# A change to a kernel

A Trainium2 kernel in Tile. Each change is traced through the code before it is run; then its result is given, and at the end why.

## The inputs

From the reference program:

~~~python
D_MODEL = 1024
BATCH = 1
SEQ = 1024
DEPTH = 1
FOX_HEADS = 8
FOX_DIM = 64
FOX_W = FOX_HEADS * FOX_DIM
DSA_HEADS = 8
DSA_DIM = 64
DSA_W = DSA_HEADS * DSA_DIM
IDX_HEADS = 8
IDX_DIM = 64
TOPK_MAX = 256
D_FF = 2816
QB = 128
ALPHA = (2.0 * DEPTH) ** 0.25
BETA = (8.0 * DEPTH) ** -0.25
LN_EPS = 1e-5
NEG_INF = -1e30
IDX_SCALE = (IDX_HEADS ** -0.5) * (IDX_DIM ** -0.5)
IN_WIDTHS = (FOX_W, FOX_W, FOX_W, FOX_HEADS,
             DSA_W, DSA_W, DSA_W, IDX_HEADS * IDX_DIM, IDX_DIM, IDX_HEADS,
             D_MODEL, D_MODEL)
IN_SCALES = (1.0, 1.0, BETA, 1.0,
             1.0, 1.0, BETA, 1.0, 1.0, 1.0,
             1.0, 1.0)
N_IN = sum(IN_WIDTHS)
kernel_name = "fox_dsa_gated_hybrid_deepnorm"
_drawn_inputs = setup_inputs
def setup_inputs(seed: int = 0) -> dict:
    key = jax.random.key(seed)
    keys = jax.random.split(key, 32)
    f32 = jnp.float32
    def nrm(k, shape, fan_in, scale=1.0):
        return jax.random.normal(k, shape, f32) * (scale * fan_in ** -0.5)
    x = jax.random.normal(keys[0], (BATCH, SEQ, D_MODEL), f32)
    in_keys = jax.random.split(keys[1], len(IN_WIDTHS))
    w_in = jnp.concatenate(
        [nrm(kk, (DEPTH, D_MODEL, w), D_MODEL, s)
         for kk, w, s in zip(in_keys, IN_WIDTHS, IN_SCALES)], axis=-1)
    b_forget = jax.random.uniform(keys[2], (DEPTH, FOX_HEADS), f32, 1.0, 6.0)
    w_branch_a = nrm(keys[3], (DEPTH, FOX_W, D_MODEL), FOX_W)
    w_branch_b = nrm(keys[4], (DEPTH, DSA_W, D_MODEL), DSA_W)
    w_out = nrm(keys[5], (DEPTH, D_MODEL, D_MODEL), D_MODEL, BETA)
    ln1_g = 1.0 + 0.02 * jax.random.normal(keys[6], (DEPTH, D_MODEL), f32)
    ln1_b = 0.02 * jax.random.normal(keys[7], (DEPTH, D_MODEL), f32)
    w_ffn_in = nrm(keys[8], (DEPTH, D_MODEL, 2 * D_FF), D_MODEL, BETA)
    w_ffn_out = nrm(keys[9], (DEPTH, D_FF, D_MODEL), D_FF, BETA)
    ln2_g = 1.0 + 0.02 * jax.random.normal(keys[10], (DEPTH, D_MODEL), f32)
    ln2_b = 0.02 * jax.random.normal(keys[11], (DEPTH, D_MODEL), f32)
    return {"x": x, "w_in": w_in, "b_forget": b_forget,
            "w_branch_a": w_branch_a, "w_branch_b": w_branch_b, "w_out": w_out,
            "ln1_g": ln1_g, "ln1_b": ln1_b,
            "w_ffn_in": w_ffn_in, "w_ffn_out": w_ffn_out,
            "ln2_g": ln2_g, "ln2_b": ln2_b}
def setup_inputs(seed=0):
    import zlib
    import numpy as np
    out = dict(_drawn_inputs(seed))
    spreads = {}
    factors = {'ln1_g': 2.732, 'ln1_b': 2.854, 'ln2_g': 2.926, 'ln2_b': 2.83}
    for name, (base, spread) in spreads.items():
        noise = np.random.default_rng([zlib.crc32(name.encode()), seed]).standard_normal(out[name].shape)
        drawn = base * np.exp(spread * noise) if base else spread * noise
        out[name] = __import__('jax').numpy.asarray(drawn.astype(out[name].dtype))
    for name, factor in factors.items():
        out[name] = (out[name] * factor).astype(out[name].dtype)
    return out
~~~

## The kernel

This version passes the check below.

~~~python
from contextlib import ExitStack
from itertools import chain
import concourse.bass as bass
import concourse.tile as tile
from concourse import mybir
from concourse._compat import with_exitstack
F32 = mybir.dt.float32
F32R = mybir.dt.float32r
BF = mybir.dt.bfloat16
I32 = mybir.dt.int32
AF = mybir.ActivationFunctionType
OP = mybir.AluOpType
AX = mybir.AxisListType
PS = bass.MemoryType.PSUM
DR = bass.MemoryType.DRAM
L = 1024
D = 1024
KT = 8
H = 8
NB = 8
FC = 22
ALPHA = 2.0 ** 0.25
LN_EPS = 1e-5
NEG = -1e30
SENT = -3e38
BIG = 2.0 ** 100
TOPK = 256
IDXT = 7
LAG = 2
W = (1, 1, 1, 1)
PW = 512
BIS = ((7, 6, 5),)
IDX_SCALE = (8 ** -0.5) * (64 ** -0.5)
NMM, NT = 2, 2
AHEAD, LASTC, HURRY = 3, 8, 100
NG = (1, 1, 2, 2, 2, 2, 2, 4)
ORDER = (3, 0, 2, 1)
PHB, PLB = 3, 3
A1 = (1, 2, 2, 2)
VD, LEAD, KSEL = 4, 5, 31
C_FQ, C_FK, C_FV, C_DQ, C_DK, C_DV, C_IQ, C_GA, C_GB, C_MISC = 0, 4, 8, 12, 16, 20, 24, 28, 36, 44
@with_exitstack
def trunk_kernel(ctx: ExitStack, tc: tile.TileContext, xT, xn, wt, wbr, wout, wfi, wfo,
                 lnp, bf, alq, alk, out):
    nc = tc.nc
    te, dve, act, pool, sp = nc.tensor, nc.vector, nc.scalar, nc.gpsimd, nc.sync
    def open_pool(name, bufs=1, **kw):
        s = ExitStack()
        p = s.enter_context(tc.tile_pool(name=name, bufs=bufs, reuse_waits="tile", **kw))
        return p, s
    cst, _c = open_pool("cst")
    ctx.enter_context(_c)
    dram, _d = open_pool("dram", space=DR)
    ctx.enter_context(_d)
    wp, _w = open_pool("wp")
    ctx.enter_context(_w)
    xm, _x = open_pool("xm")
    def f(ap):
        return ap.bitcast(F32)
    jp = wp.tile([128, 128], I32, name="jp", tag="wraw", bufs=2)
    pool.iota(jp, pattern=[[1, 128]], base=0, channel_multiplier=-1)
    identf = cst.tile([128, 128], F32, name="identf")
    dve.tensor_scalar(identf, jp, 0.0, None, op0=OP.is_equal)
    identb = cst.tile([128, 128], BF, name="identb")
    dve.tensor_copy(identb, identf)
    cmask = cst.tile([128, 128], BF, name="cmask")
    dve.tensor_scalar(cmask, jp, 0.0, NEG, op0=OP.is_gt, op1=OP.mult)
    sgn = cst.tile([128, 6, 8], F32, name="sgn")
    wab = cst.tile([128, 6, 8], F32, name="wab")
    epsb = cst.tile([128, 1], F32, name="epsb")
    dve.memset(epsb, LN_EPS)
    def load_w(src, hi=None, lo=None):
        raw = wp.tile([128, 1024], F32, name="wraw", tag="wraw", bufs=2)
        sp.dma_start(raw, src)
        if hi is None:
            hi = wp.tile([128, 1024], F32R, name="whi", tag="whi", bufs=2)
            lo = wp.tile([128, 1024], F32R, name="wlo", tag="wlo", bufs=2)
        act.activation(hi, raw, AF.Copy)
        pool.tensor_tensor(lo, raw, f(hi), op=OP.subtract)
        return hi, lo
    def mm3(ps, terms, first=True, last=True):
        n = len(terms)
        for i, (ah, al, bh, bl) in enumerate(terms):
            te.matmul(ps, ah, bh, start=(first and i == 0), stop=False)
            te.matmul(ps, al, bh, start=False, stop=False)
            te.matmul(ps, ah, bl, start=False, stop=(last and i == n - 1))
    XH, XL = [], []
    for h in range(2):
        XH.append(xm.tile([128, KT, 512], F32R, name=f"xh{h}", tag="x", bufs=4))
        XL.append(xm.tile([128, KT, 512], F32R, name=f"xl{h}", tag="x", bufs=4))
    def proj_half(ps, w, half, m=128, c0=0, n=512):
        hi, lo = w
        mm3(ps, [(hi[:, k * 128:k * 128 + m], lo[:, k * 128:k * 128 + m],
                  XH[half][:, k, c0:c0 + n], XL[half][:, k, c0:c0 + n]) for k in range(KT)])
    psA, _psA = open_pool("psA", space=PS)
    def ps_mm():
        return psA.tile([128, 512], F32, name="mm", tag="mm", bufs=NMM)
    def ps_s(nch):
        return psA.tile([128, nch, 512], F32, name="S", tag=f"S{nch}", bufs=1)
    odr = [dram.tile([4, 128, L], F32, name=f"odr{b}") for b in range(2)]
    gdr = [dram.tile([8, 128, L], F32, name=f"gdr{b}") for b in range(2)]
    fbd = dram.tile([H, 8, L], F32, name="fbd")
    ald = dram.tile([H, 2, L], F32, name="ald")
    alkd = dram.tile([2, L], F32, name="alkd")
    ydr = [dram.tile([128, D], F32, name=f"ydr{t}") for t in range(NB)]
    PAIRS = FC // 2
    abd = [[dram.tile([128, 2, 512], F32, name=f"abd{p}_{j}") for j in range(PAIRS)] for p in range(8)]
    mk, _mk = open_pool("mk")
    SM = {i: mk.tile([128, 128 * (i + 1)], F32, name=f"sm{i}") for i in range(2, 8)}
    stk, _stk = open_pool("stk")
    idx, _idx = open_pool("idx")
    def load_raw(src):
        raw = wp.tile([128, 1024], F32, name="wraw", tag="wraw", bufs=2)
        sp.dma_start(raw, src)
        return raw
    def split_w(raw, eng):
        hi = wp.tile([128, 1024], F32R, name="whi", tag="whi", bufs=2)
        lo = wp.tile([128, 1024], F32R, name="wlo", tag="wlo", bufs=2)
        act.activation(hi, raw, AF.Copy)
        eng.tensor_tensor(lo, raw, f(hi), op=OP.subtract)
        return hi, lo
    rawm = load_raw(wt[C_MISC])
    for h in range(2):
        for k in range(KT):
            xr = idx.tile([128, 512], F32, name="xr", tag=("t4", "r")[k % 2], bufs=(4, 3)[k % 2])
            sp.dma_start(xr, xT[k][:, h * 512:h * 512 + 512])
            act.activation(XH[h][:, k, :], xr, AF.Copy)
            dve.tensor_tensor(XL[h][:, k, :], xr, f(XH[h][:, k, :]), op=OP.subtract)
            if h == 0 and k == 0:
                whm, wlm = split_w(rawm, dve)
        if h == 0:
            raw0 = load_raw(wt[C_IQ])
    ik1 = idx.tile([128, L], F32R, name="ik1")
    ik2 = idx.tile([128, L], F32R, name="ik2")
    iwT = idx.tile([8, L], F32, name="iwT", tag="t4", bufs=4)
    bft = cst.tile([128, 1], F32, name="bft")
    sp.dma_start(bft[32:40], bf)
    z = idx.tile([128, L], F32, name="z", tag="t4", bufs=4)
    for h in range(2):
        s = slice(h * 512, h * 512 + 512)
        ps = ps_mm()
        proj_half(ps, (whm, wlm), h)
        act.activation(ik1[64:128, s], ps[64:128], AF.Copy)
        dve.tensor_tensor(ik2[64:128, s], ps[64:128], f(ik1[64:128, s]), op=OP.subtract)
        act.activation(iwT[0:8, s], ps[0:8], AF.Copy, scale=IDX_SCALE)
        dve.tensor_scalar(z[32:40, s], ps[32:40], bft[32:40], None, op0=OP.add)
    sp.dma_start(f(ik1[0:64]), f(ik1[64:128]))
    sp.dma_start(f(ik2[0:64]), f(ik2[64:128]))
    pw = psA.tile([128, 6, 8], F32, name="pw", tag="T", bufs=NT)
    for b in range(6):
        te.transpose(pw[:, b, :], iwT[0:8, (b + 2) * 128:(b + 3) * 128], identf[0:8, 0:8])
    act.activation(wab, pw, AF.Abs)
    act.activation(sgn, pw, AF.Sign)
    R = slice(32, 40)
    def t4(name):
        return idx.tile([128, L], F32, name=name, tag="t4", bufs=4)
    e = t4("e")
    act.activation(e[R], z[R], AF.Abs)
    act.activation(e[R], e[R], AF.Exp, scale=-1.0)
    u = t4("u")
    dve.tensor_scalar(u[R], e[R], 1.0, None, op0=OP.add)
    ln = t4("ln")
    act.activation(ln[R], u[R], AF.Ln)
    dve.scalar_tensor_tensor(e[R], u[R], 1.0, e[R], op0=OP.subtract, op1=OP.subtract)
    act.activation(u[R], ln[R], AF.Exp, scale=-1.0)
    dve.tensor_tensor(e[R], e[R], u[R], op=OP.mult)
    dve.tensor_tensor(ln[R], ln[R], e[R], op=OP.subtract)
    dve.scalar_tensor_tensor(z[R], z[R], 0.0, ln[R], op0=OP.min, op1=OP.subtract)
    one = idx.tile([128, 128], F32, name="one")
    dve.memset(one, 1.0)
    cs = e
    for b in range(NB):
        s = slice(b * 128, b * 128 + 128)
        dve.tensor_tensor_scan(cs[R, s], one[R], z[R, s], 0.0, op0=OP.mult, op1=OP.add)
    tot = cst.tile([128, NB], F32, name="tot")
    off = cst.tile([128, NB], F32, name="off")
    dve.tensor_copy(tot[R], cs[R].rearrange("p (b t) -> p b t", b=NB)[:, :, 127])
    dve.tensor_tensor_scan(off[R], one[R, :NB], tot[R], 0.0, op0=OP.mult, op1=OP.add)
    dve.tensor_tensor(off[R], off[R], tot[R], op=OP.subtract)
    dve.tensor_tensor(cs[R].rearrange("p (b t) -> p b t", b=NB),
                      cs[R].rearrange("p (b t) -> p b t", b=NB),
                      off[R][:, :, None].to_broadcast([8, NB, 128]), op=OP.add)
    rr = [idx.tile([128, L], F32R, name=f"rr{i}", tag="t4", bufs=4) for i in range(2)]
    act.activation(rr[0][R], cs[R], AF.Copy)
    dve.tensor_tensor(rr[1][R], cs[R], f(rr[0][R]), op=OP.subtract)
    sp.dma_start(fbd[:, 0, :], f(rr[0][R]))
    sp.dma_start(fbd[:, 1, :], f(rr[1][R]))
    r2 = [idx.tile([128, L], F32R, name=f"r2{i}", tag="t4", bufs=4) for i in range(2)]
    for i in range(2):
        act.activation(r2[i][R], f(rr[i][R]), AF.Copy, scale=-1.0)
        sp.dma_start(fbd[:, 6 + i, :], f(r2[i][R]))
    on = idx.tile([128, L], F32R, name="on", tag="t4", bufs=4)
    act.activation(on[R], cs[R], AF.Copy, scale=0.0, bias=1.0)
    for r in (2, 3, 4, 5):
        sp.dma_start(fbd[:, r, :], f(on[R]))
    ar = idx.tile([128, L], F32, name="ar", tag="t4", bufs=4)
    sp.dma_start(ar[0:16], alq)
    sp.dma_start(ar[32:34], alk)
    arr = idx.tile([128, L], F32R, name="arr", tag="t4", bufs=4)
    act.activation(arr[0:16], ar[0:16], AF.Copy)
    act.activation(arr[32:34], ar[32:34], AF.Copy)
    sp.dma_start(ald.rearrange("h r t -> (h r) t"), f(arr[0:16]))
    sp.dma_start(alkd, f(arr[32:34]))
    for c in range(4):
        w = split_w(raw0, pool) if c == 0 else load_w(wt[C_IQ + c])
        iq = [idx.tile([128, 768], F32R, name="iq", tag="iq", bufs=4) for _ in range(2)]
        for q, (half, c0, n, d0) in enumerate(((0, 256, 256, 0), (1, 0, 512, 256))):
            ps = ps_mm()
            proj_half(ps[:, :n], w, half, c0=c0, n=n)
            for a in range(2):
                src = ps[a * 64:a * 64 + 64, :n]
                t = iq[a][:, d0:d0 + n]
                act.activation(t[0:64], src, AF.Copy)
                dve.tensor_tensor(t[64:128], src, f(t[0:64]), op=OP.subtract)
        for a in range(2):
            h = 2 * c + a
            for i in range(2, 8):
                n = 128 * (i + 1)
                nch = 1 if n <= 512 else 2
                m = n // nch
                if nch == 1 and i == 2:
                    S = [psA.tile([128, 512], F32, name="S", tag="O", bufs=1)]
                elif i == IDXT:
                    S = [psA.tile([128, 512], F32, name="S", tag="T", bufs=NT) for _ in range(2)]
                else:
                    S = [ps_s(nch)]
                lq = iq[a][:, (i - 2) * 128:(i - 1) * 128]
                r = idx.tile([128, L], F32, name="r", tag="r", bufs=3)
                rv = r[:, :n].rearrange("p (a b) -> p a b", a=nch)
                for x in range(nch):
                    o = S[x][:, :m] if len(S) == nch == 2 else (S[0][:, x, :m] if nch == 2 or i == 3 else S[0][:, :m])
                    te.matmul(o, lq, ik1[:, x * m:x * m + m], start=True, stop=False)
                    te.matmul(o, lq, ik2[:, x * m:x * m + m], start=False, stop=True)
                    if len(S) == nch:
                        act.activation(rv[:, x], o, AF.Relu, scale=wab[:, i - 2, h:h + 1])
                if len(S) < nch:
                    act.activation(rv, S[0][:, :, :m], AF.Relu, scale=wab[:, i - 2, h:h + 1])
                if h == 0:
                    dve.tensor_scalar(SM[i], r[:, :n], sgn[:, i - 2, h:h + 1], None, op0=OP.mult)
                else:
                    dve.scalar_tensor_tensor(SM[i], r[:, :n], sgn[:, i - 2, h:h + 1], SM[i],
                                             op0=OP.mult, op1=OP.add)
    for i in range(2, 8):
        dg = SM[i][:, i * 128:]
        pool.affine_select(dg, dg, pattern=[[-1, 128]], base=0, channel_multiplier=1,
                           compare_op=OP.is_ge, fill=NEG)
    _idx.close()
    def select_by_max(i):
        for _ in range(TOPK // 8):
            m8 = mk.tile([128, 8], F32, name="m8", tag="m8", bufs=2)
            dve.max(m8, SM[i])
            dve.match_replace(SM[i], m8, SM[i], SENT)
        dve.tensor_scalar(SM[i], SM[i], SENT, -BIG, op0=OP.not_equal, op1=OP.mult)
    def select_by_bisection(blocks, tag):
        nb = len(blocks)
        def st(n, dt=I32):
            return mk.tile([128, nb], dt, name=f"{n}{tag}")
        u, mp, nt, a, u1, v1, t = (st(n) for n in ("u", "mp", "nt", "a", "u1", "v1", "t"))
        s, thr, k = (st(n, F32) for n in ("s", "thr", "k"))
        for x, i in enumerate(blocks):
            dve.memset(thr[:, x:x + 1], float(2 * TOPK - 1 - 128 * (i + 1)))
        def count(bias):
            for x, i in enumerate(blocks):
                j = at.tile([128, L], BF, name="junk", tag="junk", bufs=1)
                act.activation(j[:, :128 * (i + 1)], SM[i], AF.Sign, bias=bias(x), accum_out=s[:, x:x + 1])
            dve.tensor_tensor(a, s, thr, op=OP.is_ge)
        count(lambda x: 0.0)
        dve.tensor_scalar(u, a, 31, None, op0=OP.logical_shift_left)
        dve.tensor_scalar(mp, a, 1, None, op0=OP.subtract)
        dve.tensor_scalar(mp, mp, 0x7FFFFFFF, None, op0=OP.bitwise_and)
        for b in range(30, -1, -1):
            dve.scalar_tensor_tensor(nt, u, 1 << b, mp, op0=OP.bitwise_or, op1=OP.bitwise_xor)
            count(lambda x: f(nt)[:, x:x + 1])
            dve.scalar_tensor_tensor(u, a, b, u, op0=OP.logical_shift_left, op1=OP.bitwise_or)
        dve.tensor_scalar(u1, u, 0xFFFF, None, op0=OP.bitwise_and)
        dve.tensor_scalar(u1, u1, 1, None, op0=OP.add)
        dve.tensor_scalar(t, u, 16, None, op0=OP.logical_shift_right)
        dve.tensor_scalar(v1, u1, 16, None, op0=OP.logical_shift_right)
        dve.tensor_tensor(t, t, v1, op=OP.add)
        dve.tensor_scalar(u1, u1, 0xFFFF, None, op0=OP.bitwise_and)
        dve.scalar_tensor_tensor(u1, t, 16, u1, op0=OP.logical_shift_left, op1=OP.bitwise_or)
        dve.tensor_scalar(mp, mp, -0x80000000, None, op0=OP.bitwise_xor)
        dve.tensor_tensor(v1, u1, mp, op=OP.bitwise_xor)
        for x, i in enumerate(blocks):
            j = at.tile([128, L], BF, name="junk", tag="junk", bufs=1)
            dve.tensor_scalar(j[:, :128 * (i + 1)], SM[i], f(v1)[:, x:x + 1], 0.0, op0=OP.is_ge, op1=OP.add,
                              accum_out=s[:, x:x + 1])
        dve.tensor_scalar(a, s, float(TOPK), None, op0=OP.is_ge)
        dve.tensor_scalar(a, a, 31, 31, op0=OP.logical_shift_left, op1=OP.arith_shift_right)
        dve.tensor_tensor(v1, u, u1, op=OP.bitwise_xor)
        dve.tensor_tensor(v1, v1, a, op=OP.bitwise_and)
        dve.tensor_tensor(v1, v1, u, op=OP.bitwise_xor)
        dve.tensor_tensor(v1, v1, mp, op=OP.bitwise_xor)
        dve.tensor_scalar(t, v1, 0x7FFFFFFF, None, op0=OP.bitwise_and)
        dve.tensor_scalar(k, f(t), 2.0 ** -126, None, op0=OP.is_ge)
        dve.tensor_tensor(k, k, f(v1), op=OP.mult)
        for x, i in enumerate(blocks):
            S, ki, ci = SM[i], k[:, x:x + 1], s[:, x:x + 1]
            j = at.tile([128, L], BF, name="junk", tag="junk", bufs=1)
            dve.tensor_scalar(j[:, :128 * (i + 1)], S, ki, 0.0, op0=OP.is_gt, op1=OP.add, accum_out=ci)
            dve.tensor_scalar(ci, ci, -1.0, float(TOPK), op0=OP.mult, op1=OP.add)
            for c in range(0, 128 * (i + 1), 512):
                m = min(512, 128 * (i + 1) - c)
                Sc = S[:, c:c + m]
                e = at.tile([128, 512], BF, name="e", tag="e")[:, :m]
                cum = at.tile([128, 512], F32, name="cum", tag="cum")[:, :m]
                dve.tensor_scalar(e, Sc, ki, None, op0=OP.is_equal)
                dve.tensor_tensor_scan(cum, e, e, 0.0, op0=OP.add, op1=OP.max)
                dve.scalar_tensor_tensor(e, cum, ci, e, op0=OP.is_le, op1=OP.mult)
                if c + m < 128 * (i + 1):
                    dve.tensor_tensor(ci, ci, cum[:, m - 1:m], op=OP.subtract)
                dve.scalar_tensor_tensor(Sc, Sc, ki, e, op0=OP.is_gt, op1=OP.add)
                dve.tensor_scalar(Sc, Sc, BIG, BIG, op0=OP.mult, op1=OP.subtract)
    at, _at = open_pool("at")
    def proj_steps(ps, w, half):
        hi, lo = w
        for k in range(KT):
            mm3(ps, [(hi[:, k * 128:k * 128 + 128], lo[:, k * 128:k * 128 + 128],
                      XH[half][:, k], XL[half][:, k])], k == 0, k == KT - 1)
            yield
    def gate(br, c):
        w = load_w(wt[(C_GA, C_GB)[br] + c])
        for h in range(2):
            ps = ps_mm()
            yield from proj_steps(ps, w, h)
            g = at.tile([128, 512], F32, name="g", tag="g", bufs=2)
            act.activation(g, ps, AF.Tanh, scale=0.5)
            sp.dma_start(gdr[br][c, :, h * 512:h * 512 + 512], g)
    def project(br, pr, made):
        qc, kc, vc = ((C_FQ, C_FK, C_FV), (C_DQ, C_DK, C_DV))[br]
        T = [[stk.tile([128, L], F32R, name=nm, tag=nm, bufs=3) for nm in ("Q1", "K1", "Q2", "K2")]
             for _ in range(2)]
        w = load_w(wt[qc + pr])
        for h in range(2):
            s = slice(h * 512, h * 512 + 512)
            ps = ps_mm()
            yield from proj_steps(ps, w, h)
            for a in range(2):
                Q1 = T[a][0]
                src = ps[a * 64:a * 64 + 64]
                act.activation(Q1[0:64, s], src, AF.Copy, scale=0.125)
                dve.scalar_tensor_tensor(Q1[64:128, s], src, 0.125, f(Q1[0:64, s]),
                                         op0=OP.mult, op1=OP.subtract)
        w = load_w(wt[kc + pr])
        for h in range(2):
            s = slice(h * 512, h * 512 + 512)
            ps = ps_mm()
            yield from proj_steps(ps, w, h)
            for a in range(2):
                K1, K2 = T[a][1], T[a][3]
                src = ps[a * 64:a * 64 + 64]
                act.activation(K1[0:64, s], src, AF.Copy)
                dve.tensor_tensor(K2[0:64, s], src, f(K1[0:64, s]), op=OP.subtract)
        for a in range(2):
            hd = 2 * pr + a
            Q1, K1, Q2, K2 = T[a]
            sp.dma_start(f(Q2[0:64]), f(Q1[0:64]))
            sp.dma_start(f(K1[64:128]), f(K1[0:64]))
            if br == 0:
                sp.dma_start(f(Q2[64:68]), fbd[hd, 0:4])
                sp.dma_start(f(K2[64:68]), fbd[hd, 4:8])
            else:
                sp.dma_start(f(Q2[64:66]), ald[hd])
                sp.dma_start(f(K2[64:66]), alkd)
        V = [at.tile([128, NB, 128], F32R, name="V", tag="V", bufs=3) for _ in range(2)]
        made += [t + [v] for t, v in zip(T, V)]
        w = load_w(wt[vc + pr])
        vT = []
        def turn_v(h):
            tv = ps_mm().rearrange("p (t c) -> p t c", t=4)
            for t in range(4):
                te.transpose(tv[:, t, :], vT[h][:, t * 128:t * 128 + 128], identf)
            for a in range(2):
                src = tv[:, :, a * 64:a * 64 + 64]
                hv = V[a][:, h * 4:h * 4 + 4, 0:64]
                act.activation(hv, src, AF.Copy)
                dve.tensor_tensor(V[a][:, h * 4:h * 4 + 4, 64:128], src, f(hv), op=OP.subtract)
        for h in range(2):
            ps = ps_mm()
            for k, _ in enumerate(proj_steps(ps, w, h)):
                if h and k == VD:
                    turn_v(0)
                yield
            vT.append(at.tile([128, 512], F32, name="vT", tag="g", bufs=2))
            act.activation(vT[h], ps, AF.Copy)
        late.append(lambda: turn_v(1))
    def weigh(br, G, P, Q1, K1, Q2, K2):
        nb = 4 if br == 0 else 2
        if True:
            for i in (2 * G, 2 * G + 1):
                n = 128 * (i + 1)
                nn = max(n, 256)
                nch = 1 if n <= 512 else 2
                m = nn // nch
                S = ps_s(nch)
                qs = slice(i * 128, i * 128 + 128)
                diag = br == 0 or i < 2
                d0 = i * 128 - (nch - 1) * m
                for x in range(nch):
                    ks = slice(x * m, x * m + m)
                    te.matmul(S[:, x, :m], Q1[:, qs], K1[:, ks], start=True, stop=False)
                    if diag and x == nch - 1:
                        te.matmul(S[:, x, d0:d0 + 128], identb, cmask, start=False, stop=False)
                    te.matmul(S[:, x, :m], Q2[:64 + nb, qs], K2[:64 + nb, ks], start=False, stop=True)
                m = n // nch
                Sv = S[:, :nch, :m]
                p = at.tile([128, L], F32, name="p", tag="p", bufs=4)[:, :n]
                pv = p.rearrange("p (a b) -> p a b", a=nch)
                st = at.tile([128, 4], F32, name="st", tag="st", bufs=6)
                if diag:
                    dve.tensor_reduce(st[:, 1:2], Sv, axis=AX.XY, op=OP.max, negate=True)
                    act.activation(pv, Sv, AF.Exp, bias=st[:, 1:2], accum_out=st[:, 2:3])
                else:
                    dve.tensor_tensor_reduce(pv, Sv, SM[i].rearrange("p (a b) -> p a b", a=nch), 1.0, SENT,
                                             op0=OP.add, op1=OP.max, accum_out=st[:, 0:1])
                    dve.tensor_scalar(st[:, 1:2], st[:, 0:1], -1.0, None, op0=OP.mult)
                    act.activation(p, p, AF.Exp, bias=st[:, 1:2], accum_out=st[:, 2:3])
                dve.reciprocal(st[:, 3:4], st[:, 2:3])
                for c in range(0, n, PW):
                    pc = p[:, c:min(n, c + PW)]
                    pool.tensor_scalar(pc, pc, st[:, 3:4], 1.0, op0=OP.mult, op1=OP.mult)
                P.append(p)
                yield
    def average(br, hd, G, P, V):
        if True:
            O = psA.tile([128, 256], F32, name="O", tag="O", bufs=1)
            def turn(y):
                T = psA.tile([128, 512], F32, name="T", tag="T", bufs=NT)
                ph = at.tile([128, 512], F32R, name="ph", tag="ph", bufs=PHB)
                pl = at.tile([128, 512], F32R, name="pl", tag="pl", bufs=PLB)
                last = y == G
                blocks = [(1, 0, 0), (2, 0, 1), (3, 1, 1)] if last else \
                    [(0, 0, 0), (1, 0, 1), (2, 1, 0), (3, 1, 1)]
                if last:
                    blocks = [(2, 0, 0), (3, 0, 1), (1, 1, 1)]
                    c = 128
                    pool.memset(f(ph[:, 0:128]), 0.0)
                    pool.memset(f(pl[:, 0:128]), 0.0)
                else:
                    c = 0
                for s, jj, qq in blocks:
                    j = 2 * y + jj
                    te.transpose(T[:, s * 128:s * 128 + 128], P[qq][:, j * 128:j * 128 + 128], identf)
                act.activation(ph[:, c:], T[:, c:], AF.Copy)
                dve.tensor_tensor(pl[:, c:], T[:, c:], f(ph[:, c:]), op=OP.subtract)
                return last, ph, pl
            def gather(y, last, ph, pl):
                for jj in range(2):
                    j = 2 * y + jj
                    r0 = ((1 - jj) if last else jj) * 256
                    te.matmul(O, V[:, j, :], ph[:, r0:r0 + 256], start=(j == 0), stop=False)
                    te.matmul(O, V[:, j, :], pl[:, r0:r0 + 256], start=False, stop=(last and jj == 1))
            ready = []
            for y in range(G + 1):
                ready.append(turn(y))
                yield
                if len(ready) > LAG:
                    gather(y - LAG, *ready.pop(0))
                    if y < G or ready:
                        yield
            while ready:
                gather(G + 1 - len(ready), *ready.pop(0))
                if ready:
                    yield
            o = at.tile([64, 256], F32, name="o", tag="o", bufs=3)
            act.activation(o, O[64:128], AF.Copy)
            dve.tensor_tensor(o, O[0:64], o, op=OP.add)
            r0 = (hd % 2) * 64
            sp.dma_start(odr[br][hd // 2, r0:r0 + 64, G * 256:G * 256 + 256], o)
            yield
    gates = [gate(br, c) for br in range(2) for c in range(8)]
    units = [[] for _ in range(8)]
    late = []
    def filler():
        count = 0
        for n in range(8):
            for g in [gates.pop(0) for _ in range(NG[n])] + \
                    ([project(*divmod(n + 1, 4), units[n + 1])] if n < 7 else []):
                for _ in g:
                    count += 1
                    if late and count >= VD:
                        late.pop()()
                    yield
                count = 0
        while late:
            late.pop()()
    total = [16 * g + (48 if n < 7 else 0) for n, g in enumerate(NG)]
    done = [0]
    def fill(work, upto):
        while done[0] < upto:
            done[0] += 1
            next(work, None)
    def scores(k, P):
        n, a, G = todo[k]
        return weigh(n // 4, G, P, *units[n][a][:4])
    todo = [(n, a, G) for n in range(8) for a in range(2) for G in ORDER]
    order = tc.manual_schedule(engines={te.engine})
    order.__enter__()
    for _ in project(0, 0, units[0]):
        pass
    work = filler()
    P = []
    for _ in scores(0, P):
        fill(work, done[0] + LEAD)
    lead = done[0]
    for k, (n, a, G) in enumerate(todo):
        Pn = []
        ahead = scores(k + 1, Pn) if k < 63 else iter(())
        back = average(n // 4, 2 * (n % 4) + a, G, P, units[n][a][4])
        nb = 2 * (G + 1)
        slots = [back] * nb
        slots.insert(A1[G], ahead)
        slots.insert(0, ahead)
        if k == KSEL:
            for blocks in BIS:
                select_by_bisection(blocks, blocks[0])
            for i in range(2, 8):
                if not any(i in blocks for blocks in BIS):
                    select_by_max(i)
        at0 = done[0]
        part = sum(W[g] for _, _, g in todo[8 * n:k + 1])
        goal = sum(total[:n]) + total[n] * part // (2 * sum(W)) + lead * (64 - k) // 64
        for x, g in enumerate(slots):
            next(g, None)
            fill(work, at0 + (goal - at0) * (x + 1) // len(slots))
        for g in (ahead, back):
            for _ in g:
                pass
        P = Pn
    for _ in work:
        pass
    order.__exit__(None, None, None)
    _at.close()
    _psA.close()
    psB, _psB = open_pool("psB", space=PS)
    def ps_b():
        return psB.tile([128, 512], F32, name="ob", tag="ob", bufs=4)
    _stk.close()
    _mk.close()
    bp, _bp = open_pool("bp")
    wo, _wo = open_pool("wo", side="right")
    WOH, WOL = [], []
    for k in range(KT):
        WOH.append(wo.tile([128, D], F32R, name=f"woh{k}"))
        WOL.append(wo.tile([128, D], F32R, name=f"wol{k}"))
    def load_raw_b(src, shape):
        raw = bp.tile(shape, F32, name="braw", tag="braw", bufs=2)
        sp.dma_start(raw, src)
        return raw
    def load_o(o, br, s):
        for k in range(0, 4, 2):
            raw = load_raw_b(odr[br][k:k + 2, :, s].rearrange("k p t -> p k t"), [128, 2, 512])
            act.activation(o[:, 0, k:k + 2], raw, AF.Copy)
            dve.tensor_tensor(o[:, 1, k:k + 2], raw, f(o[:, 0, k:k + 2]), op=OP.subtract)
    def load_wb(br, c2):
        raw = load_raw(wbr[br, c2])
        wh, wl = (wp.tile([128, 1024], F32R, name=n, tag=n, bufs=2) for n in ("whi", "wlo"))
        act.activation(wh, raw, AF.Copy)
        pool.tensor_tensor(wl[:, 0:512], raw[:, 0:512], f(wh[:, 0:512]), op=OP.subtract)
        dve.tensor_tensor(wl[:, 512:1024], raw[:, 512:1024], f(wh[:, 512:1024]), op=OP.subtract)
        return wh, wl
    MH, ML, WB = [None] * 2, [None] * 2, [None] * 2
    for h in (1, 0):
        s = slice(h * 512, h * 512 + 512)
        if h:
            O = [xm.tile([128, 2, 4, 512], F32R, name=f"oh{br}", tag="x", bufs=4) for br in range(2)]
        else:
            O = [bp.tile([128, 2, 4, 512], F32R, name=f"ol{br}") for br in range(2)]
        MH[h] = xm.tile([128, KT, 512], F32R, name=f"mh{h}", tag="x", bufs=4)
        ML[h] = xm.tile([128, KT, 512], F32R, name=f"ml{h}", tag="x", bufs=4)
        load_o(O[0], 0, s)
        load_o(O[1], 1, s)
        for c2 in (range(4) if h else range(3, -1, -1)):
            m = []
            for br in range(2):
                if h or c2 < 3:
                    with tc.high_priority(offset=HURRY):
                        WB[br] = load_wb(br, c2)
                wh, wl = WB[br]
                for x in range(2):
                    c = 2 * c2 + x
                    g = bp.tile([128, 512], F32, name="g", tag="g", bufs=7)
                    sp.dma_start(g, gdr[br][c, :, s])
                    ps = ps_b()
                    mm3(ps, [(wh[:, b0:b0 + 128], wl[:, b0:b0 + 128], O[br][:, 0, k], O[br][:, 1, k])
                             for k, b0 in enumerate(range(x * 512, x * 512 + 512, 128))])
                    dve.scalar_tensor_tensor(g, g, 1.0, ps, op0=OP.add, op1=OP.mult)
                    m.append(g)
                    if br:
                        dve.tensor_tensor(g, g, m[x], op=OP.add)
                        act.activation(MH[h][:, c], g, AF.Copy, scale=0.5)
                        dve.scalar_tensor_tensor(ML[h][:, c], g, 0.5, f(MH[h][:, c]),
                                                 op0=OP.mult, op1=OP.subtract)
            k = c2 + 4 * (1 - h)
            raw = load_raw_b(wout[k * 128:k * 128 + 128], [128, 1024])
            act.activation(WOH[k], raw, AF.Copy)
            pool.tensor_tensor(WOL[k], raw, f(WOH[k]), op=OP.subtract)
    _bp.close()
    order = tc.manual_schedule(engines={te.engine})
    order.__enter__()
    fin, _fin = open_pool("fin")
    TOK = [(t + 4) % NB for t in range(NB)]
    Y = [fin.tile([128, D], F32, name=f"y{t}") for t in range(NB)]
    for t in range(NB):
        sp.dma_start(Y[t], xn[TOK[t] * 128:TOK[t] * 128 + 128])
    def ln_vec(pool_, i):
        v = pool_.tile([128, D], F32, name=f"ln{i}")
        sp.dma_start(v, lnp[i:i + 1].to_broadcast([128, D]))
        return v
    def add_half(y, ns, ps, bs, n):
        dve.scalar_tensor_tensor(y[:, ns], y[:, ns], ALPHA, ps, op0=OP.mult, op1=OP.add)
        dve.bn_stats(bs[:, n, :], y[:, ns])
    def layer_norm(pool_, y, bs, g, b, spread=False):
        mv = pool_.tile([128, 6], F32, name="mv", tag="mv", bufs=2)
        dve.bn_aggr(mv[:, 0:2], bs)
        act.activation(mv[:, 2:3], mv[:, 1:2], AF.Sqrt, bias=epsb)
        dve.reciprocal(mv[:, 3:4], mv[:, 2:3])
        dve.tensor_scalar(mv[:, 4:5], mv[:, 1:2], LN_EPS, mv[:, 3:4], op0=OP.add, op1=OP.mult)
        dve.scalar_tensor_tensor(mv[:, 5:6], mv[:, 4:5], -0.5, mv[:, 3:4], op0=OP.mult, op1=OP.mult)
        dve.scalar_tensor_tensor(mv[:, 4:5], mv[:, 5:6], 1.5, mv[:, 3:4], op0=OP.add, op1=OP.mult)
        for n in range(2):
            ns = slice(n * 512, n * 512 + 512)
            dve.scalar_tensor_tensor(y[:, ns], y[:, ns], mv[:, 0:1], g[:, ns], op0=OP.subtract, op1=OP.mult)
            if spread:
                act.activation(y[:, ns], y[:, ns], AF.Copy, scale=mv[:, 4:5])
                pool.tensor_tensor(y[:, ns], y[:, ns], b[:, ns], op=OP.add)
            else:
                dve.scalar_tensor_tensor(y[:, ns], y[:, ns], mv[:, 4:5], b[:, ns], op0=OP.mult, op1=OP.add)
            yield ns
    def turn(src, h, l):
        tp = psB.tile([128, 4, 128], F32, name="tp", tag="tp", bufs=4)
        for k in range(4):
            te.transpose(tp[:, k, :], src[:, k * 128:k * 128 + 128], identf)
        act.activation(h, tp, AF.Copy)
        dve.tensor_tensor(l, tp, f(h), op=OP.subtract)
    x0h = xm.tile([128, KT, 512], F32R, name="x0h", tag="x", bufs=4)
    x0l = xm.tile([128, KT, 512], F32R, name="x0l", tag="x", bufs=4)
    x1h = xm.tile([128, KT, 512], F32R, name="x1h", tag="x", bufs=4)
    x1l = xm.tile([128, KT, 512], F32R, name="x1l", tag="x", bufs=4)
    B11, B21 = ((x0h[:, q * 4:q * 4 + 4], x0l[:, q * 4:q * 4 + 4]) for q in range(2))
    B22, T1 = ((x1h[:, q * 4:q * 4 + 4], x1l[:, q * 4:q * 4 + 4]) for q in range(2))
    def first_half(t):
        s = slice(t * 128, t * 128 + 128)
        for q, (h, l) in enumerate((B11, B21)):
            turn(Y[t][:, q * 512:q * 512 + 512], h[:, :, s], l[:, :, s])
    def sums(t, eng):
        a, b = slice(0, 512), slice(512, 1024)
        y, z = Y[t], Y[t + 4]
        r = fin.tile([128, 512], F32, name="r2", tag="r2", bufs=4)
        eng.tensor_tensor(y[:, a], z[:, a], y[:, a], op=OP.subtract)
        eng.tensor_tensor(r, z[:, b], y[:, a], op=OP.subtract)
        eng.tensor_tensor(z[:, a], z[:, b], z[:, a], op=OP.subtract)
        eng.tensor_tensor(y[:, b], y[:, b], r, op=OP.subtract)
        return [(r, T2), (z[:, a], T3), (y[:, a], T1), (z[:, b], B22), (y[:, b], T4)]
    g1, b1 = ln_vec(fin, 0), ln_vec(fin, 1)
    T2, T3, T4 = [], [], []
    made = []
    for t in range(NB):
        half, c0 = divmod(TOK[t] * 128, 512)
        bs = fin.tile([128, 2, 6], F32, name="bs", tag="bs", bufs=2)
        for n in range(2):
            ns = slice(n * 512, n * 512 + 512)
            ps = ps_b()
            mm3(ps, [(MH[half][:, k, c0:c0 + 128], ML[half][:, k, c0:c0 + 128],
                      WOH[k][:, ns], WOL[k][:, ns]) for k in range(KT)])
            add_half(Y[t], ns, ps, bs, n)
        for _ in layer_norm(fin, Y[t], bs, g1, b1):
            pass
        sp.dma_start(ydr[t], Y[t])
        if t >= 4:
            first_half(t - 4)
            made.append(sums(t - 4, pool if t < 7 else dve))
    _wo.close()
    ffr, _ffr = open_pool("ffr", side="right")
    for T, n in ((T2, "t2"), (T3, "t3"), (T4, "t4")):
        T += [ffr.tile([128, 4, 512], F32R, name=f"{n}{x}") for x in "hl"]
    turns = [(src, [v[:, :, t * 128:t * 128 + 128] for v in T]) for t, m in enumerate(made) for src, T in m]
    def some_turns(n):
        for src, (h, l) in turns[:n]:
            turn(src, h, l)
        del turns[:n]
    ring = [(wp, "whi", 2), (wp, "wlo", 2), (wp, "whi", 2), (wp, "wlo", 2)] + [(ffr, "ws", 2)] * 2
    def slot():
        at_ = ring.pop(0)
        ring.append(at_)
        return at_[0].tile([128, 2, 512], F32R, name="w", tag=at_[1], bufs=at_[2])
    def split(s, raw):
        act.activation(s[:, 0], raw, AF.Copy)
        pool.tensor_tensor(s[:, 1], raw, f(s[:, 0]), op=OP.subtract)
    def product(ps, w, x, first=True, last=True):
        mm3(ps, [(w[:, 0, k * 128:k * 128 + 128], w[:, 1, k * 128:k * 128 + 128], x[0][:, k], x[1][:, k])
                 for k in range(4)], first, last)
    def c11(bank, w, between=None):
        ps = bank()
        product(ps, w[0], B11)
        u = ffr.tile([128, 2, 512], F32, name="u", tag="u", bufs=AHEAD)
        act.activation(u[:, 0], ps, AF.Copy)
        if between:
            between()
        ps = bank()
        product(ps, w[1], B21)
        dve.tensor_tensor(u[:, 1], ps, u[:, 0], op=OP.add)
        act.activation(u[:, 1], u[:, 1], AF.Silu)
        return u
    ahead = []
    some_turns(4)
    for c in range(AHEAD):
        raw = load_raw(wfi[c])
        w = [slot(), slot()]
        split(w[0], raw[:, 0:512])
        split(w[1], raw[:, 512:1024])
        ahead.append(c11(ps_b, w, lambda: some_turns(4)))
        some_turns(4)
    _fin.close()
    _psB.close()
    psC, _psC = open_pool("psC", space=PS)
    def ps_c():
        return psC.tile([128, 512], F32, name="pb", tag="pb", bufs=8)
    ffl, _ffl = open_pool("ffl")
    ring[0:0] = [(ffl, "wt0", 1)]
    ring += [(ffl, f"wt{k}", 1) for k in range(1, 4)]
    for c in range(FC):
        g = load_raw(wfi[c])
        up = ffl.tile([128, 1024], F32, name="wup", tag="wup", bufs=2)
        sp.dma_start(up, wfi[FC + c])
        g1_, g2_, u1_, u2_ = g[:, 0:512], g[:, 512:1024], up[:, 0:512], up[:, 512:1024]
        new = c >= len(ahead)
        a11, a12 = (slot(), slot()) if new else (None, None)
        s2, s3, s1, s4, a22 = (slot() for _ in range(5))
        r1, r2, r3, r4 = (ffl.tile([128, 512], F32, name="ss", tag="ss", bufs=4) for _ in range(4))
        dve.tensor_tensor(r1, u1_, u2_, op=OP.add)
        dve.tensor_tensor(r2, r1, g1_, op=OP.subtract)
        dve.tensor_tensor(r3, g1_, u1_, op=OP.subtract)
        dve.tensor_tensor(r4, g2_, r2, op=OP.subtract)
        if new:
            split(a11, g1_)
            split(a12, g2_)
        split(s2, r2)
        split(s3, r3)
        split(s1, r1)
        split(s4, r4)
        split(a22, u2_)
        u = c11(ps_c, (a11, a12)) if new else ahead[c]
        h = ffl.tile([128, 2, 512], F32, name="h", tag="h", bufs=3)
        U, sg, h0, h1 = u[:, 0], u[:, 1], h[:, 0], h[:, 1]
        def add(to, w, x, *more):
            ps = ps_c()
            product(ps, w, x)
            for o, i in ((to, to), *more) if to is not None else more:
                dve.tensor_tensor(o, ps, i, op=OP.add)
        add(U, s2, T2)
        add(None, s3, T3, (h0, U))
        add(None, s1, T1, (h1, h0), (U, U))
        add(U, s4, B22)
        act.activation(U, U, AF.Silu)
        add(h0, a22, T4)
        dve.tensor_tensor(h1, h1, U, op=OP.mult)
        dve.tensor_tensor(h0, h0, sg, op=OP.mult)
        j, x = divmod(c, 2)
        cols = slice(x * 256, x * 256 + 256)
        wb = ffl.tile([128, 4, 256], F32, name="wb", tag="wb", bufs=1)
        for y in range(2):
            rows = wfo[(2 * j + y) * 128:(2 * j + y + 1) * 128]
            sp.dma_start(wb[:, 2 * y:2 * y + 2], rows.rearrange("p (a n) -> p a n", a=2)[:, :, cols])
        b11, b12, b21, b22 = (wb[:, y] for y in range(4))
        dve.tensor_tensor(b11, b12, b11, op=OP.subtract)
        dve.tensor_tensor(b12, b22, b12, op=OP.subtract)
        dve.tensor_tensor(b22, b22, b11, op=OP.subtract)
        dve.tensor_tensor(b21, b21, b22, op=OP.subtract)
        for p, b in ((5, b11), (7, b12), (6, b22), (4, b21)):
            sp.dma_start(abd[p][j][:, 1, cols], b)
        if x == 0:
            even, even_u = h, U
            continue
        a11, a21, a12, a22 = even[:, 0], even[:, 1], h0, h1
        for p, a in ((1, a11), (2, a12), (4, a22)):
            sp.dma_start(abd[p][j][:, 0], a)
        q2, q3, q4 = U, sg, even_u
        dve.tensor_tensor(q3, a11, a21, op=OP.subtract)
        dve.tensor_tensor(a21, a21, a22, op=OP.add)
        dve.tensor_tensor(q2, a21, a11, op=OP.subtract)
        dve.tensor_tensor(q4, a12, q2, op=OP.subtract)
        for p, a in ((7, q3), (5, a21), (6, q2), (3, q4)):
            sp.dma_start(abd[p][j][:, 0], a)
    _ffl.close()
    _ffr.close()
    _psC.close()
    fe, _fe = open_pool("fe")
    fy, _fy = open_pool("fy", side="right")
    psD, _psD = open_pool("psD", space=PS)
    fring = []
    def prepare(p, j):
        k = len(fring)
        fring.append(None)
        if k % 2 == 0:
            big = xm.tile([128, 2, 4, 512], F32R, name="fs", tag="x", bufs=4) if k // 2 % 6 < 4 else \
                fe.tile([128, 2, 4, 512], F32R, name="fs", tag="fs", bufs=2)
            fring[k] = big
        s = fring[k - k % 2][:, k % 2]
        if 2 <= k < 6:
            raw = f(wp.tile([128, 1024], F32R, name="w", tag=("whi", "wlo")[k % 2], bufs=2))
        elif k < 7 or k % 3 == 0:
            raw = wp.tile([128, 1024], F32, name="wraw", tag="wraw", bufs=2)
        else:
            raw = fe.tile([128, 1024], F32, name="fraw", tag="fraw", bufs=4)
        if p > 3:
            sp.dma_start(raw, abd[p][j].rearrange("p a n -> p (a n)"))
        else:
            r0, c0 = (2 * j + (p > 1)) * 128, (p > 2) * 512
            sp.dma_start(raw[:, 512:1024], wfo[r0:r0 + 128, c0:c0 + 512])
            sp.dma_start(raw[:, 0:512], abd[p][j][:, 0])
        act.activation(s[:, 0:2].rearrange("p a n -> p (a n)"), raw, AF.Copy)
        dve.tensor_tensor(s[:, 2], raw[:, 0:512], f(s[:, 0]), op=OP.subtract)
        pool.tensor_tensor(s[:, 3], raw[:, 512:1024], f(s[:, 1]), op=OP.subtract)
        return s[:, 0], s[:, 2], s[:, 1], s[:, 3]
    def step(acc, t, tiles, j):
        s = slice(t * 128, t * 128 + 128)
        mm3(acc[t], [(ah[:, s], al[:, s], bh, bl) for ah, al, bh, bl in tiles], j == 0, j + len(tiles) == PAIRS)
    us = [fy.tile([128, 512], F32, name=f"us{t}") for t in range(4)]
    bss = [fy.tile([128, 2, 6], F32, name=f"bs{t}") for t in range(NB)]
    yt, V2 = [], []
    ha, hb = slice(0, 512), slice(512, 1024)
    def scaled(o, i):
        dve.scalar_tensor_tensor(o, o, ALPHA, i, op0=OP.mult, op1=OP.add)
    def plus(o, ps, a=None):
        dve.tensor_tensor(o, ps, o if a is None else a, op=OP.add)
    def closing(p, t, ps):
        y, z = (yt + [None] * NB)[t:t + 5:4]
        u, bs, bz = us[t], bss[t], bss[t + 4]
        if p == 1:
            act.activation(u, ps, AF.Copy)
        elif p == 2:
            scaled(y[:, ha], ps)
            plus(y[:, ha], u)
            dve.bn_stats(bs[:, 0, :], y[:, ha])
        elif p == 6:
            plus(u, ps)
            scaled(z[:, ha], u)
        elif p == 5:
            v = fy.tile([128, 512], F32, name="v", tag="v", bufs=2)
            plus(v, ps, u)
            scaled(y[:, hb], v)
            scaled(z[:, hb], v)
        elif p == 3:
            plus(y[:, hb], ps)
            dve.bn_stats(bs[:, 1, :], y[:, hb])
            for ns in layer_norm(fy, y, bs, *V2, True):
                sp.dma_start(out[TOK[t] * 128:TOK[t] * 128 + 128, ns], y[:, ns])
        elif p == 7:
            plus(z[:, hb], ps)
            dve.bn_stats(bz[:, 1, :], z[:, hb])
            plus(z[:, ha], ps)
        else:
            plus(z[:, ha], ps)
            dve.bn_stats(bz[:, 0, :], z[:, ha])
            for ns in layer_norm(fy, z, bz, *V2, t < 2):
                sp.dma_start(out[t * 128:t * 128 + 128, ns], z[:, ns])
    for p in (1, 2, 6, 5, 3, 7, 4):
        acc = [psD.tile([128, 512], F32, name="acc", tag="acc", bufs=8) for _ in range(4)]
        tiles = []
        for j in range(PAIRS):
            if j == 8 and p in (2, 6):
                for t in range(4):
                    yt.append(fy.tile([128, D], F32, name=f"y{len(yt)}"))
                    sp.dma_start(yt[-1], ydr[len(yt) - 1])
            elif j == 4 and p == 5:
                V2.extend((ln_vec(fy, 2), ln_vec(fy, 3)))
            if p == 1 and j < 6:
                with tc.high_priority(offset=HURRY):
                    tiles.append(prepare(p, j))
            else:
                tiles.append(prepare(p, j))
            if p != 4 or j < PAIRS - LASTC:
                for t in range(4):
                    step(acc, t, tiles[j:], j)
        for t in range(4):
            if p == 4:
                step(acc, t, tiles[PAIRS - LASTC:], PAIRS - LASTC)
            closing(p, t, acc[t])
    order.__exit__(None, None, None)
    _psD.close()
    _fe.close()
    _x.close()
    _fy.close()
def _layout(i):
    import numpy as np
    def chunks(w):
        k, n = w.shape
        return w.reshape(k // 128, 128, n // 128, 128).transpose(2, 1, 0, 3)
    x = np.asarray(i["x"])[0]
    w = np.asarray(i["w_in"])[0]
    misc = np.zeros((1024, 128), w.dtype)
    misc[:, 0:8] = w[:, 3656:3664]
    misc[:, 32:40] = w[:, 1536:1544]
    misc[:, 64:128] = w[:, 3592:3656]
    tr = np.concatenate([w[:, 0:1536], w[:, 1544:3080], w[:, 3080:3592], w[:, 3664:5712], misc], axis=1)
    wt = chunks(tr).reshape(-1, 128, 1024)
    wbr = np.stack([chunks(np.asarray(i[n])[0]) for n in ("w_branch_a", "w_branch_b")])
    wbr = wbr.reshape(2, 4, 2, 128, 512).transpose(0, 1, 3, 2, 4).reshape(2, 4, 128, 1024)
    wfi = chunks(np.asarray(i["w_ffn_in"])[0]).reshape(-1, 128, 1024)
    lnp = np.stack([np.asarray(i[n])[0] for n in ("ln1_g", "ln1_b", "ln2_g", "ln2_b")])
    t = np.arange(1024, dtype=np.float32)
    alq = np.zeros((16, 1024), np.float32)
    for h in range(8):
        alq[2 * h] = -(2.0 ** -(h + 1)) * t
        alq[2 * h + 1] = 2.0 ** -(h + 1)
    alk = np.stack([np.ones(1024, np.float32), t])
    return {"xT": x.T, "xn": x, "wt": wt, "wbr": wbr, "wout": np.asarray(i["w_out"])[0],
            "wfi": wfi, "wfo": np.asarray(i["w_ffn_out"])[0], "lnp": lnp,
            "bf": np.asarray(i["b_forget"]).reshape(8, 1), "alq": alq, "alk": alk}
def kernel(**inputs):
    import numpy as _np
    import concourse.bacc as _bacc
    import concourse.tile as _tile
    from concourse import mybir as _mybir
    from concourse.bass_utils import run_bass_kernel_spmd as _run
    nc = _bacc.Bacc("TRN2", target_bir_lowering=False, num_devices=1)
    arrays, args = {}, {}
    for name, a in _layout(inputs).items():
        a = _np.ascontiguousarray(a)
        arrays[f"in_{name}_dram"] = a
        args[name] = nc.dram_tensor(f"in_{name}_dram", a.shape, _mybir.dt.from_np(a.dtype),
                                    kind="ExternalInput").ap()
    args["xT"] = args["xT"].rearrange("(k p) t -> k p t", p=128)
    o = nc.dram_tensor("out_0_dram", (1024, 1024), _mybir.dt.float32, kind="ExternalOutput").ap()
    with _tile.TileContext(nc) as tc:
        trunk_kernel(tc, **args, out=o)
    r = _run(nc, [arrays], core_ids=[0])
    return r.results[0]["out_0_dram"].reshape(1, 1024, 1024)
~~~

## The check

Each version is built for the chip and then run in the instruction-level simulator with its race detector on. The run must end, and the outputs must be finite and agree with the reference within bounds. A version can fail by a data race, a semaphore race, a deadlock, NaN or inf, wrong values, a read of memory that it has not written, or a refusal by the build. The simulator fills memory that was never written with NaN and refuses most reads of bytes that still belong to an earlier tile. Tile gives a tile its slot at its first write; tiles of one tag take their slots in the order in which the code first writes them, while other ready work may be reordered; a deadlock over slots is found when the kernel is built.

## Change 1, to the kernel above

~~~diff
--- before.py
+++ after.py
@@ -33,7 +33,7 @@
 IDX_SCALE = (8 ** -0.5) * (64 ** -0.5)
 NMM, NT = 2, 2
 AHEAD, LASTC, HURRY = 3, 8, 100
-NG = (1, 1, 2, 2, 2, 2, 2, 4)
+NG = (1, 1, 1, 2, 2, 2, 2, 4)
 ORDER = (3, 0, 2, 1)
 PHB, PLB = 3, 3
 A1 = (1, 2, 2, 2)
@@ -201,6 +201,18 @@
     act.activation(arr[32:34], ar[32:34], AF.Copy)
     sp.dma_start(ald.rearrange("h r t -> (h r) t"), f(arr[0:16]))
     sp.dma_start(alkd, f(arr[32:34]))
+    def proj_steps(ps, w, half):
+        hi, lo = w
+        for k in range(KT):
+            mm3(ps, [(hi[:, k * 128:k * 128 + 128], lo[:, k * 128:k * 128 + 128],
+                  XH[half][:, k], XL[half][:, k])], k == 0, k == KT - 1)
+            yield
+    def half_gate(br, c, w, h, tile):
+        ps = ps_mm()
+        yield from proj_steps(ps, w, h)
+        g = tile()
+        act.activation(g, ps, AF.Tanh, scale=0.5)
+        sp.dma_start(gdr[br][c, :, h * 512:h * 512 + 512], g)
     for c in range(4):
         w = split_w(raw0, pool) if c == 0 else load_w(wt[C_IQ + c])
         iq = [idx.tile([128, 768], F32R, name="iq", tag="iq", bufs=4) for _ in range(2)]
@@ -212,6 +224,10 @@
                 t = iq[a][:, d0:d0 + n]
                 act.activation(t[0:64], src, AF.Copy)
                 dve.tensor_tensor(t[64:128], src, f(t[0:64]), op=OP.subtract)
+        if c == 0:
+            wg = load_w(wt[C_GA])
+        first = half_gate(0, 0, wg, c, lambda: idx.tile([128, L], F32, name="r", tag="r", bufs=3)[:, :512]) \
+            if c < 2 else iter(())
         for a in range(2):
             h = 2 * c + a
             for i in range(2, 8):
@@ -240,6 +256,10 @@
                 else:
                     dve.scalar_tensor_tensor(SM[i], r[:, :n], sgn[:, i - 2, h:h + 1], SM[i],
                                              op0=OP.mult, op1=OP.add)
+                if a or i > 4:
+                    next(first, None)
+        for _ in first:
+            pass
     for i in range(2, 8):
         dg = SM[i][:, i * 128:]
         pool.affine_select(dg, dg, pattern=[[-1, 128]], base=0, channel_multiplier=1,
@@ -312,20 +332,10 @@
                 dve.scalar_tensor_tensor(Sc, Sc, ki, e, op0=OP.is_gt, op1=OP.add)
                 dve.tensor_scalar(Sc, Sc, BIG, BIG, op0=OP.mult, op1=OP.subtract)
     at, _at = open_pool("at")
-    def proj_steps(ps, w, half):
-        hi, lo = w
-        for k in range(KT):
-            mm3(ps, [(hi[:, k * 128:k * 128 + 128], lo[:, k * 128:k * 128 + 128],
-                      XH[half][:, k], XL[half][:, k])], k == 0, k == KT - 1)
-            yield
     def gate(br, c):
         w = load_w(wt[(C_GA, C_GB)[br] + c])
         for h in range(2):
-            ps = ps_mm()
-            yield from proj_steps(ps, w, h)
-            g = at.tile([128, 512], F32, name="g", tag="g", bufs=2)
-            act.activation(g, ps, AF.Tanh, scale=0.5)
-            sp.dma_start(gdr[br][c, :, h * 512:h * 512 + 512], g)
+            yield from half_gate(br, c, w, h, lambda: at.tile([128, 512], F32, name="g", tag="g", bufs=2))
     def project(br, pr, made):
         qc, kc, vc = ((C_FQ, C_FK, C_FV), (C_DQ, C_DK, C_DV))[br]
         T = [[stk.tile([128, L], F32R, name=nm, tag=nm, bufs=3) for nm in ("Q1", "K1", "Q2", "K2")]
@@ -468,7 +478,7 @@
             r0 = (hd % 2) * 64
             sp.dma_start(odr[br][hd // 2, r0:r0 + 64, G * 256:G * 256 + 256], o)
             yield
-    gates = [gate(br, c) for br in range(2) for c in range(8)]
+    gates = [gate(br, c) for br in range(2) for c in range(8)][1:]
     units = [[] for _ in range(8)]
     late = []
     def filler():
~~~

### Trace

1. The hunks, in order.
 - `NG` loses one gate at n=2, so its sum goes from 16 to 15.
 - `proj_steps` moves up, and a new `half_gate(br, c, w, h, tile)` uses tag `mm` in `psA` and `gdr`.
 - At c==0 there is an extra `wg = load_w(wt[C_GA])`, on tags `wraw`, `whi`, `wlo` (2 slots each).
 - A generator `first` is made for c<2; its output tile comes from `idx` tag `r` (3 slots).
 - `next(first, None)` runs inside the a/i loops, followed by a drain `for _ in first: pass`.
 - `gate` now calls `half_gate` with an `at` tile of tag `g`.
 - `gates` drops its first element with `[1:]`.

2. Names. `half_gate(0, 0, wg, c, ...)` binds br=0, gate chunk 0, `h` = outer c. Its `h` and `c` are parameters, so the outer `h = 2 * c + a` does not alter them while the generator is suspended. The parameter `tile` hides the module only inside that function. The lambda captures only `idx`, `F32` and `L`, none rebound by a loop. `wg` is bound at c=0 and read at c=0 and c=1; Python passes the same tiles both times. `mm3`, `XH`, `XL` and `gdr` are defined above. The `at` lambda is first called when a gate runs, after `at` is opened. All names resolve.

3. Count of `next`. For a=0, `i > 4` gives i=5,6,7: three calls. For a=1, all six i: six more, nine in total. `proj_steps` yields 8 times, for k=0..7. Calls 1 to 8 issue k=0..7 and the ninth issues the Tanh and the store. At a=1, i=7 the half is complete, and the drain finds nothing. At c=0 columns 0..511 of `gdr[0][0]` are stored, at c=1 columns 512..1023. The factor `scale=0.5` and the chunk `wt[C_GA]` equal those of the old `gate(0, 0)`. Values agree.

4. Weight slots. In tag `whi` the first writes are: `whm` slot 0, c=0's `w` slot 1, `wg` slot 0, c=1's `w` slot 1, then c=2's and c=3's. `wg` overwrites `whm`, whose last reads are the two misc `proj_half` calls before the c loop. Could c=1's load overwrite `wg` while half 1 still needs it? No: it takes slot 1, last read by c=0's two projections, and `wg` keeps slot 0 until its last readers, the c=1 gate matmuls, are done. `wlo` runs the same way. `wraw` goes `jp` 0, `rawm` 1, `raw0` 0, wg's raw 1, c=1's raw 0; each earlier tile is finished by operations that precede it. No tile waits on a later one.

5. PSUM. `mm` has 2 banks, S1 one, S2 two, T two, O one: 8, unchanged. At c=0 the `mm` sequence is q=0 bank A, q=1 bank B, the gate bank A; c=1 has q=0 bank B, q=1 bank A, gate bank B. While the gate's accumulation is open, the interleaved index matmuls write banks of S1, S2, T and O. Could one of their `start=True` flags clear the gate's written bits? The Trainium skill's PSUM page says the clear covers only the 2 KiB bank holding the output, by the quadrants written, so the gate bank keeps its partial sum. The gate starts once, at k=0, and stops at k=7; the 24 matmuls write one tile, so dependencies keep their order. c=1's q=1 needs bank A, which the Tanh of c=0 frees; that Tanh needs only the gate matmuls and an `r` slot.

6. Tag `r`. The gate tile is first written by the ninth call, after the `r` of i=7. With three slots it replaces the tile three first-writes back, the `r` of a=1, i=5, whose last reader is the vector operation into `SM[5]`, already issued. The next `r`, at c=1 a=0 i=2, takes the slot of i=6; the `r` that takes the gate tile's slot waits for its store. That store reads `g[:, :512]`, fully written by the Tanh. ScalarE reads PSUM and writes SBUF in F32, and the DMA reads SBUF into DRAM, so the operands are legal. The slot is already `[128, L]` F32, and `idx` does not grow.

7. Closing `idx`. `at` may reuse bytes of `idx`. The last gate store is at c=1, and two more index rounds follow. The store is a tracked accessor of the `r` tile, so its slot's reuse waits on it. `wg` lives in `wp`, which stays open. No stale access appears.

8. Does the gate list still match `NG`? 1+1+1+2+2+2+2+4 = 15, and 16-1 = 15 generators remain, starting at `gate(0, 1)`. `gates.pop(0)` never meets an empty list, and none is left over. All 16 chunks of `gdr` are written: chunk 0 early, the others by `filler`.

9. Pacing at n=2. `total[2]` is now 16+48 = 64, matching 16 gate yields plus 48 projection yields. `lead` is 2*5 = 10. Question: is `units[3]` filled before `scores(24, ...)` is called at the start of k=23? After k=22 the goal relative to n=2 is 64*7//8 + 10*42//64 = 56+6 = 62. `made +=` runs on resumption after gate 16 + Q 16 + K 16 yields, at step 49; 62 is past it. Before the change the total was 80, giving 70+6 against 65.

10. V of unit 3. Its second half is transposed by `late` at the fourth step of the next generator. After k=23 the surplus is 10*41//64 = 6, at least 4, so `turn_v(1)` has been issued before k=24's `average`. For unit 2, after k=15 the surplus is 10*49//64 = 7. From n=3 on, goals relative to each block's start are unchanged, since `total[n]` and `lead` are. At n=7, `total` is 64, and the trailing `for _ in work` drains the rest.

11. Slots in the manually ordered part. Tag `g` loses two gate tiles from its sequence, an even number for two slots. Each block still has at least one gate before its projection, so `vT[1]` is still consumed by the delayed turn at step 4 before the gate's g at step 16 and that half's at step 8. The first gate `g` is written after step 8, and its slot is the older `vT[0]`, read by `turn_v(0)` already. No cycle. `whi` shifts by one parity, and every load there still waits only on a generator already finished.

12. Weighing. No fault was found. The riskiest new access is c=1's reading of `wg` across c=1's own `load_w`; with `bufs=2` that load gets the other slot, and `wg` keeps its own until the gate has read it. The next riskiest is the shortened block n=2, closed by 62 against 49. The forecast is a pass.

Verdict before the run: it passes the check (chance of passing: 93 in 100).

### Result

The version passed the check. It also gave the right result on a Trainium2 chip.

## Why change 1 passed

A near version deadlocked:

~~~text
DeadlockException: Deadlock detected!
Tile Q1_1352 (needed by I-1411, InstActivation from kernel.py::351) is waiting for a slot of tag 'Q1' (without tag= or offset=, a tile's tag is its name) of pool 'stk' (bufs=3); all of that tag's slots are held by Q1_1120, Q1_1124, Q1_1348.
Tile mm_1539 (needed by I-1540, InstMatmult from kernel.py::84) is waiting for a slot of tag 'mm' (without tag= or offset=, a tile's tag is its name) of pool 'psA' (bufs=2); all of that tag's slots are held by mm_1362, mm_1413.
[cut]
~~~

From that version to this one:

~~~diff
--- before.py
+++ after.py
@@ -34,5 +34,5 @@
 NMM, NT = 2, 2
 AHEAD, LASTC, HURRY = 3, 8, 100
-NG = (0, 1, 2, 2, 2, 2, 2, 4)
+NG = (1, 1, 1, 2, 2, 2, 2, 4)
 ORDER = (3, 0, 2, 1)
 PHB, PLB = 3, 3
~~~

The place most easily broken is the fourth `Q1` tile. `project` makes two per unit with `bufs=3`, so a unit's second head waits until the preceding unit's first head has had its last scores. Both `mm` slots hold the Q halves that must be copied into that tile, and the manual PE order then reaches K's first matmul, step 17 of `project`.

In the near version `NG[0]` is 0, so `total[0]` is 48. The goals are 16 after k=0 and 21 after k=1, so step 17 is issued in k=1, while `scores(3)` comes only in k=2. `Q1_1352` and `mm_1539` wait as printed; that `mm_1539` is K's first half is likely.

`NG = (1, 1, 1, 2, ...)` puts 16 gate steps first. K then starts at step 33. The goals at n=0 are 18, 25 and 33, and in k=2 both rows of `scores(3)` are issued at x=0 and x=3, before the last slot reaches 33. At n=2, where the change cuts `NG` to 1, k=18 ends at 31 of the block, after `scores(19)`. The rule comes from the code and the message. The extra gate in the index phase closes as traced.

The trace in hindsight. The forecast was right. Steps 3, 4, 6 and 8 settled the moved gate. One claim is false: step 11's "every load there still waits only on a generator already finished". V's weights take the two-slot `whi` place of Q's weights in the same, unfinished `project`; the Q matmuls are merely issued earlier. The same step's "`whi` shifts by one parity" holds only up to the gate of n=2: the load added in the index phase is taken away there, so from `project(0, 3)` on the number of earlier loads is as before. Steps 9 and 10 tested only whether filler work comes too late. Nothing tested whether it comes too early for `Q1`, and step 11's "No cycle" covered `g` and `whi` alone. The pass settles the doubts about building and slots; it showed no cycle in `Q1`.

To carry over. When a change removes filler ahead of a projection in a manually ordered PE stream, check both ends: that the tiles are made in time, and that the projection does not need a third PSUM slot before the scores that free its short-ringed operand tile are issued.
